# Wait counts of the two-tile depthwise convolution on the vector engine, and the scratch output of the second RMS norm

A Trainium2 kernel in raw Bass, reviewed for correctness before it was run.

## The reference

~~~python
import math
import jax, jax.numpy as jnp
from jax import lax
import numpy as np
D_MODEL = 1024
BATCH = 1
SEQ = 256
DEPTH = 1
D_CONV = D_MODEL
CONV_WIDTH = 31
N_HEADS = 8
HEAD_DIM = 64
V_DIM = 2 * HEAD_DIM
ROT_DIM = HEAD_DIM // 4
ROPE_THETA = 500000.0
Q_BLOCK = 128
QK_W = N_HEADS * 2 * HEAD_DIM
V_W = N_HEADS * V_DIM
N_EXPERTS = 32
TOP_K = 4
D_FF = D_MODEL
SWIGLU_ALPHA = 1.702
SWIGLU_LIMIT = 7.0
EPS = 1e-6
IN_COLS = 2 * D_CONV + 2 * QK_W + V_W + 2 * D_MODEL
kernel_name = 'hybrid_conformer_diffattn_moe_block'
def rms_norm(x, g):
    xf = x.astype(jnp.float32)
    y = xf * lax.rsqrt(jnp.mean(xf * xf, axis=-1, keepdims=True) + EPS)
    return (y * g.astype(jnp.float32)).astype(x.dtype)
def layer_norm(x, g, b):
    xf = x.astype(jnp.float32)
    mu = jnp.mean(xf, axis=-1, keepdims=True)
    var = jnp.mean(jnp.square(xf - mu), axis=-1, keepdims=True)
    y = (xf - mu) * lax.rsqrt(var + EPS)
    return (y * g.astype(jnp.float32) + b.astype(jnp.float32)).astype(x.dtype)
def rope_tables(positions):
    inv = ROPE_THETA ** (-jnp.arange(0, ROT_DIM, 2, dtype=jnp.float32) / ROT_DIM)
    ang = positions.astype(jnp.float32)[..., None] * inv
    return jnp.cos(ang)[:, :, None, None, :], jnp.sin(ang)[:, :, None, None, :]
def partial_rope(t, cos, sin):
    rot, rest = t[..., :ROT_DIM], t[..., ROT_DIM:]
    x1, x2 = rot[..., :ROT_DIM // 2], rot[..., ROT_DIM // 2:]
    rot = jnp.concatenate([x1 * cos - x2 * sin, x2 * cos + x1 * sin], axis=-1)
    return jnp.concatenate([rot.astype(t.dtype), rest], axis=-1)
def conformer_conv(u_glu, conv_w, conv_b, ln_g, ln_b, w_out, b_out):
    a, gt = jnp.split(u_glu, 2, axis=-1)
    u = a * jax.nn.sigmoid(gt)
    u = lax.conv_general_dilated(
        u, conv_w[:, None, :], window_strides=(1,),
        padding=[(CONV_WIDTH - 1, 0)],
        dimension_numbers=('NWC', 'WIO', 'NWC'),
        feature_group_count=D_CONV) + conv_b
    u = jax.nn.silu(layer_norm(u, ln_g, ln_b))
    return u @ w_out + b_out
def diff_attention(q, k, v, lam, lam_init, subln_g):
    B, S = q.shape[0], q.shape[1]
    nb = S // Q_BLOCK
    scale = HEAD_DIM ** -0.5
    qb = q.reshape(B, nb, Q_BLOCK, N_HEADS, 2, HEAD_DIM).transpose(1, 0, 2, 3, 4, 5)
    k_pos = jnp.arange(S)
    def block(args):
        qi, i = args
        s = jnp.einsum('bqhcd,bkhcd->bhcqk', qi, k,
                       preferred_element_type=jnp.float32) * scale
        q_pos = i * Q_BLOCK + jnp.arange(Q_BLOCK)
        causal = k_pos[None, :] <= q_pos[:, None]
        p = jax.nn.softmax(jnp.where(causal, s, -jnp.inf), axis=-1)
        a = p[:, :, 0] - lam * p[:, :, 1]
        return jnp.einsum('bhqk,bkhe->bqhe', a.astype(v.dtype), v)
    o = lax.map(block, (qb, jnp.arange(nb)))
    o = o.transpose(1, 0, 2, 3, 4).reshape(B, S, N_HEADS, V_DIM)
    o = rms_norm(o, subln_g) * (1.0 - lam_init)
    return o.reshape(B, S, V_W)
def mixer(h, cos, sin, w_in, conv_w, conv_b, conv_ln_g, conv_ln_b, w_conv_out, b_conv_out,
          q_norm_g, k_norm_g, lambda_q1, lambda_k1, lambda_q2, lambda_k2, lam_init,
          subln_g, w_attn_out, b_gate, w_o):
    B, S = h.shape[0], h.shape[1]
    u = h @ w_in
    c0 = 2 * D_CONV
    u_conv, q, k, v, g = jnp.split(
        u, [c0, c0 + QK_W, c0 + 2 * QK_W, c0 + 2 * QK_W + V_W], axis=-1)
    y_conv = conformer_conv(u_conv, conv_w, conv_b, conv_ln_g, conv_ln_b, w_conv_out, b_conv_out)
    q = partial_rope(rms_norm(q.reshape(B, S, N_HEADS, 2, HEAD_DIM), q_norm_g), cos, sin)
    k = partial_rope(rms_norm(k.reshape(B, S, N_HEADS, 2, HEAD_DIM), k_norm_g), cos, sin)
    v = v.reshape(B, S, N_HEADS, V_DIM)
    lam = (jnp.exp(jnp.sum(lambda_q1 * lambda_k1).astype(jnp.float32))
           - jnp.exp(jnp.sum(lambda_q2 * lambda_k2).astype(jnp.float32)) + lam_init)
    y_attn = diff_attention(q, k, v, lam, lam_init, subln_g) @ w_attn_out
    g_conv, g_attn = jnp.split(jax.nn.sigmoid(g + b_gate), 2, axis=-1)
    return (g_conv * y_conv + g_attn * y_attn) @ w_o
def moe(h, w_router, b_router, w_up, b_up, w_down, b_down):
    B, S, D = h.shape
    t = h.reshape(B * S, D)
    logits = (t @ w_router + b_router).astype(jnp.float32)
    top_vals, top_idx = lax.top_k(logits, TOP_K)
    wts = jax.nn.softmax(top_vals, axis=-1)
    combine = jnp.sum(jax.nn.one_hot(top_idx, N_EXPERTS, dtype=jnp.float32) * wts[..., None],
                      axis=1).astype(t.dtype)
    y = jnp.zeros_like(t)
    for e in range(N_EXPERTS):
        gu = t @ w_up[e] + b_up[e]
        glu = jnp.minimum(gu[:, 0::2], SWIGLU_LIMIT)
        lin = jnp.clip(gu[:, 1::2], -SWIGLU_LIMIT, SWIGLU_LIMIT)
        act = glu * jax.nn.sigmoid(SWIGLU_ALPHA * glu) * (lin + 1.0)
        y = y + combine[:, e:e + 1] * (act @ w_down[e] + b_down[e])
    return y.reshape(B, S, D)
def setup_inputs(seed: int = 0) -> dict:
    key = jax.random.key(seed)
    ks = jax.random.split(key, 32)
    f32 = jnp.float32
    L = DEPTH
    def nrm(k, shape, scale):
        return jax.random.normal(k, shape, f32) * scale
    return {
        'x': nrm(ks[0], (BATCH, SEQ, D_MODEL), 1.0),
        'c': nrm(ks[1], (BATCH, D_MODEL), 1.0),
        'positions': (jnp.arange(SEQ, dtype=jnp.int32)[None, :]
                      + jax.random.randint(ks[2], (BATCH, 1), 0, 1024, dtype=jnp.int32)),
        'w_ada': nrm(ks[3], (L, D_MODEL, 6 * D_MODEL), 0.5 * D_MODEL ** -0.5),
        'b_ada': nrm(ks[4], (L, 6 * D_MODEL), 0.02),
        'norm1_g': 1.0 + nrm(ks[5], (L, D_MODEL), 0.1),
        'w_in': nrm(ks[6], (L, D_MODEL, IN_COLS), D_MODEL ** -0.5),
        'conv_w': nrm(ks[7], (L, CONV_WIDTH, D_CONV), CONV_WIDTH ** -0.5),
        'conv_b': nrm(ks[8], (L, D_CONV), 0.02),
        'conv_ln_g': 1.0 + nrm(ks[9], (L, D_CONV), 0.1),
        'conv_ln_b': nrm(ks[10], (L, D_CONV), 0.02),
        'w_conv_out': nrm(ks[11], (L, D_CONV, D_MODEL), D_CONV ** -0.5),
        'b_conv_out': nrm(ks[12], (L, D_MODEL), 0.02),
        'q_norm_g': 1.0 + nrm(ks[13], (L, HEAD_DIM), 0.1),
        'k_norm_g': 1.0 + nrm(ks[14], (L, HEAD_DIM), 0.1),
        'lambda_q1': nrm(ks[15], (L, HEAD_DIM), 0.1),
        'lambda_k1': nrm(ks[16], (L, HEAD_DIM), 0.1),
        'lambda_q2': nrm(ks[17], (L, HEAD_DIM), 0.1),
        'lambda_k2': nrm(ks[18], (L, HEAD_DIM), 0.1),
        'subln_g': 1.0 + nrm(ks[19], (L, V_DIM), 0.1),
        'w_attn_out': nrm(ks[20], (L, V_W, D_MODEL), V_W ** -0.5),
        'b_gate': nrm(ks[21], (L, 2 * D_MODEL), 0.02),
        'w_o': nrm(ks[22], (L, D_MODEL, D_MODEL), D_MODEL ** -0.5),
        'norm2_g': 1.0 + nrm(ks[23], (L, D_MODEL), 0.1),
        'w_router': nrm(ks[24], (L, D_MODEL, N_EXPERTS), D_MODEL ** -0.5),
        'b_router': nrm(ks[25], (L, N_EXPERTS), 0.01),
        'w_up': nrm(ks[26], (L, N_EXPERTS, D_MODEL, 2 * D_FF), D_MODEL ** -0.5),
        'b_up': nrm(ks[27], (L, N_EXPERTS, 2 * D_FF), 0.02),
        'w_down': nrm(ks[28], (L, N_EXPERTS, D_FF, D_MODEL), D_FF ** -0.5),
        'b_down': nrm(ks[29], (L, N_EXPERTS, D_MODEL), 0.02),
    }
def reference(x, c, positions, w_ada, b_ada, norm1_g, w_in, conv_w, conv_b, conv_ln_g, conv_ln_b,
              w_conv_out, b_conv_out, q_norm_g, k_norm_g, lambda_q1, lambda_k1, lambda_q2, lambda_k2,
              subln_g, w_attn_out, b_gate, w_o, norm2_g, w_router, b_router, w_up, b_up, w_down, b_down):
    cos, sin = rope_tables(positions)
    c_act = jax.nn.silu(c)
    for l in range(DEPTH):
        lam_init = 0.8 - 0.6 * math.exp(-0.3 * l)
        mod = (c_act @ w_ada[l] + b_ada[l])[:, None, :]
        shift1, scale1, gate1, shift2, scale2, gate2 = jnp.split(mod, 6, axis=-1)
        h = rms_norm(x, norm1_g[l]) * (1.0 + scale1) + shift1
        x = x + gate1 * mixer(h, cos, sin, w_in[l], conv_w[l], conv_b[l], conv_ln_g[l], conv_ln_b[l],
                              w_conv_out[l], b_conv_out[l], q_norm_g[l], k_norm_g[l],
                              lambda_q1[l], lambda_k1[l], lambda_q2[l], lambda_k2[l], lam_init,
                              subln_g[l], w_attn_out[l], b_gate[l], w_o[l])
        h = rms_norm(x, norm2_g[l]) * (1.0 + scale2) + shift2
        x = x + gate2 * moe(h, w_router[l], b_router[l], w_up[l], b_up[l], w_down[l], b_down[l])
    return x
_drawn_inputs = setup_inputs
def setup_inputs(seed=0):
    import zlib
    import numpy as np
    out = dict(_drawn_inputs(seed))
    spreads = {}
    factors = {'conv_b': 6.231,
     'conv_ln_g': 3.539,
     'conv_ln_b': 8.0,
     'b_conv_out': 6.887,
     'q_norm_g': 4.637,
     'k_norm_g': 5.349,
     'lambda_q1': 6.327,
     'lambda_k1': 8.0,
     'lambda_q2': 6.476,
     'lambda_k2': 8.0,
     'subln_g': 2.964,
     'b_gate': 8.0,
     'b_router': 4.571,
     'b_up': 8.0,
     'b_down': 8.0}
    for name, (base, spread) in spreads.items():
        noise = np.random.default_rng([zlib.crc32(name.encode()), seed]).standard_normal(out[name].shape)
        drawn = base * np.exp(spread * noise) if base else spread * noise
        out[name] = __import__('jax').numpy.asarray(drawn.astype(out[name].dtype))
    for name, factor in factors.items():
        out[name] = (out[name] * factor).astype(out[name].dtype)
    return out
~~~

## The kernel before

This version failed with a data race:

~~~text
RaceCondition: Single-core race (core 0)
READ(conv_acc) without proper synchronization with prior op WRITE(conv_acc) which is DVE instruction #106, but this READ is only synchronized with DVE instructions through #105.
Prior Instruction I-979 : DVE TensorScalarPtr wait:S[dve_step]>=91 out=[dt.float32@conv_acc_set+256:[[2048, 128], [1, 256]]] in=[dt.float32@u_conv_set+315:[[2288, 128], [1, 256]], dt.float32@convw_set+61:[[256, 128], [1, 1]], dt.float32@conv_acc_set+256:[[2048, 128], [1, 256]]] op0=AluOpType.mult reverse0=False op1=AluOpType.add reverse1=False apply_transpose=False is_tensor_scalar_addr=False is_scalar_tensor_tensor=True is_tensor_tensor_scan=False negate_second_output=False  update:S[dve_step]++1
Current Instruction I-983 : DVE TensorScalarPtr wait:S[dve_step]>=92 out=[dt.float32@conv_acc_set+256:[[2048, 128], [1, 256]]] in=[dt.float32@u_conv_set+316:[[2288, 128], [1, 256]], dt.float32@convw_set+62:[[256, 128], [1, 1]], dt.float32@conv_acc_set+256:[[2048, 128], [1, 256]]] op0=AluOpType.mult reverse0=False op1=AluOpType.add reverse1=False apply_transpose=False is_tensor_scalar_addr=False is_scalar_tensor_tensor=True is_tensor_tensor_scan=False negate_second_output=False  update:S[conv_done]++1
~~~

Parts that the change does not touch are left out, as marked.

~~~python
from contextlib import ExitStack
import concourse.bass as bass
from concourse import mybir
F32 = mybir.dt.float32
BF16 = mybir.dt.bfloat16
I32 = mybir.dt.int32
U32 = mybir.dt.uint32
ALU = mybir.AluOpType
ACT = mybir.ActivationFunctionType
AX = mybir.AxisListType.X
P = 128
T = 256
TT = T // P
D = 1024
KD = D // P
NB = 512
HEADS = 8
HD = 64
VD = 128
ROT = 16
HALF = ROT // 2
THETA = 500000.0
TAPS = 31
PAD = TAPS - 1
EXPERTS = 32
TOPK = 4
SLOTS = 64
UCOLS = 64
EPS = 1e-6
PARTS = 5
MEAN_AT, VAR_AT = 2, 4
ALPHA = 1.702
LIMIT = 7.0
LAM_INIT = 0.2
SUBLN = 1.0 - LAM_INIT
BLOCKF = KD * NB
RING = 6
NSLOT = 12
SLOTF = 2 * D
MASKED = -1e30
UNROUTED = -4096.0
TWO_PI = 6.283185307179586
TWO_PI_HI = 6.28125
TWO_PI_MID = 0.0019350051879882812
TWO_PI_LO = 3.0199159819567e-07
ROUND = 12582912.0
PI_F = 3.1415925
def build(nc, x, c, positions, w_ada, b_ada, norm1_g, w_in, conv_w, conv_b, conv_ln_g, conv_ln_b,
# ... lines 49 to 51 left out
    with ctx:
        def sb(name, shape, dt=F32):
            return ctx.enter_context(nc.sbuf_tensor(name, shape, dt))
        def sem(name):
            return ctx.enter_context(nc.semaphore(name))
        W = sb("weights", [P, RING * BLOCKF])
        x_tok = sb("x_tok", [P, TT, D])
        buf_c = sb("buf_c", [P, TT, D])
        buf_d = sb("buf_d", [P, KD, T])
# ... lines 61 to 64 left out
        v_tok = sb("v_tok", [P, TT, D])
        gates = sb("gates", [P, TT, 2 * D])
        h1, q_tok = buf_c, buf_c
        oT = buf_c[:, :, :].rearrange("p a b -> p (a b)").rearrange("p (k t) -> p k t", k=KD)
# ... lines 69 to 77 left out
        combT, rankT, routedT = (buf_k[0:EXPERTS, 1, T * i:T * i + T] for i in range(3))
        early = gates[:, :, :].rearrange("p a b -> p (a b)")
        ada_bias = early[:, 0:3 * NB].rearrange("p (g n) -> p g n", g=3)
        g1_rows = early[:, 3 * NB:4 * NB]
        convw_rows = early[0:TAPS, 4 * NB:6 * NB]
        col_rows = early[0:32, 6 * NB:6 * NB + P]
        lam_in = early[:, 3200:3456].rearrange("p (i e) -> p i e", i=4)
# ... lines 85 to 87 left out
        qk_sq = early[:, 4 * NB:5 * NB]
        h2 = gates[:, 0, :].rearrange("p (t d) -> p t d", t=TT)
        h2T = gates[:, 1, :].rearrange("p (k t) -> p k t", k=KD)
        area_q = buf_d[:, :, :].rearrange("p a b -> p (a b)")
        area_k = u_conv[:, :, :].rearrange("p a b -> p (a b)")
# ... lines 93 to 133 left out
        eps = sb("eps", [P, 1])
        ssq = sb("ssq", [P, 16])
        rstd = sb("rstd", [P, 16])
        qk_ss = sb("qk_ss", [P, 2, 8])
# ... lines 138 to 163 left out
        PS = [ctx.enter_context(nc.psum_tensor(f"bank{i}", [P, NB], F32)) for i in range(8)]
        UP = [PS[0], PS[1]]
        DOWN, TR = PS[2], PS[3]
        Y = [[PS[4], PS[5]], [PS[6], PS[7]]]
# ... lines 168 to 180 left out
        glu_sig, qk_ready, rope_ready, rope_arg = (sem(n) for n in ("glu_sig", "qk_ready", "rope_ready", "rope_arg"))
        act_step, dve_step, x_ssq = sem("act_step"), sem("dve_step"), sem("x_ssq")
        sc_full, s_max, exp_done, pa_ready, aT_ready, o_ready, v_ready = (
            sem(n) for n in ("sc_full", "s_max", "exp_done", "pa_ready", "aT_ready", "o_ready", "v_ready"))
# ... lines 185 to 230 left out
        SHIFT = (RING - len(blocks)) % RING
# ... lines 232 to 257 left out
        HT_USE = use_of["h1T", 0]
        CONV_USE = use_of["conv", 0]
        QK_USE = use_of["qk", 0]
        V_USE = use_of["v", 0]
        QKT_USE = use_of["qkT", 0]
        ADA_USE = [use_of["ada", 0], use_of["ada", 1]]
        YC_USE = use_of["y_conv", 0]
        OT_USE = use_of["oT", 0]
        YA_USE = use_of["y_attn", 0]
        MT_USE = use_of["mixT", 0]
        WO_USE = use_of["w_o", 0]
        H2T_USE = [use_of["h2T", i] for i in range(4)]
        LG_USE = [use_of["logits", i] for i in range(TT)]
        RT_USE = use_of["routing", 0]
        CNT_USE = use_of["counts", 0]
        END_USE = use_of["ends", 0]
        UN_USE = use_of["units", 0]
        MEAN_USE, VAR_USE = use_of["mean", 0], use_of["var", 0]
# ... lines 276 to 303 left out
        def _(sp):
# ... lines 305 to 311 left out
            for n, src in enumerate(blocks):
                if n == 3:
                    sp.dma_start(x_tok[:], x[0].rearrange("(t p) d -> p t d", p=P)).then_inc(in_x, 16)
                if n >= RING:
                    sp.wait_ge(*used[n - RING])
                sp.dma_start(blk(n), src).then_inc(blk_full[place(n)], 16)
            def load_unit(e, wait):
                for i in range(NSLOT):
                    wait(i)
                    pair = 2 * P * (i % 4)
                    if i < 8:
                        col = D * (i // 4)
                        src = w_up[0, e, pair:pair + 2 * P, col:col + D]
                    else:
                        src = w_down[0, e, pair:pair + 2 * P, :]
                    if not isinstance(e, int):
# ... lines 328 to 332 left out
            with sp.Fori(1, loads) as n:
                e = sp.value_load(unit_i[0:1, bass.ds(n + UCOLS, 1)], min_val=0, max_val=EXPERTS - 1)
                before = sp.value_load(unit_i[0:1, bass.ds(n + 2 * UCOLS, 1)], min_val=0, max_val=46)
                def slot_used(i):
                    if i % 4 == 3:
                        sp.wait_ge((up_done[0], up_done[1], down_done)[i // 4], before + 1)
                    else:
                        sp.wait_ge(w_free, before * 9 + 3 * (i // 4) + i % 4 + 1)
                load_unit(bass.ds(e, 1), slot_used)
            for tt in range(TT):
                sp.wait_ge(out_ready, 2 * tt + 2)
                sp.dma_start(out[0, tt * P:(tt + 1) * P, :], x_tok[:, tt, :]).then_inc(stored, 16)
            sp.wait_ge(stored, 32)
        @block.gpsimd
        def _(pool):
# ... lines 348 to 410 left out
            for piece in range(3):
                src = b_up[0, :, D * piece:D * piece + D] if piece < 2 else b_down[0]
                dst = ebias[:, D * piece:D * piece + D]
                for q in range(3):
# ... lines 415 to 422 left out
        MADE = 1 + 1 + 4 + 1 + 1 + 1 + 2 + 1 + TT + (1 + 2) + (1 + 3) + 1 + 1 + 1 + HALF + 1
        @block.scalar
        def _(act_e):
# ... lines 426 to 438 left out
                load(qk_g[:, i, :], w.to_broadcast([P, HD]), in_small)
            for tt in range(TT):
                load(pos_i[:, tt:tt + 1], positions[0, tt * P:(tt + 1) * P].rearrange("(p o) -> p o", o=1), in_small)
            load(br_b[:], b_router.to_broadcast([P, EXPERTS]), in_bias)
            for q in range(3):
                load(bias_f[32 * q:32 * q + 4, :], b_gate[0].rearrange("(i n) -> i n", n=NB), in_rowsb)
                load(bias_f[32 * q + 4:32 * q + 6, :], b_conv_out[0].rearrange("(i n) -> i n", n=NB), in_rowsb)
            for gi in range(4):
                load(ada_bias[32 * gi:32 * gi + 32, 1:3, :],
                     b_ada[0:1, :].rearrange("o (g i n) -> o g i n", g=3, i=4)[:, 1:3, gi, :].to_broadcast([32, 2, NB]), in_rows2)
            act_e.wait_ge(in_x, 16)
            for tt in range(TT):
                s.activation(buf_k[:, tt, :], x_tok[:, tt, :], ACT.Square, accum_out=ssq[:, tt:tt + 1]).then_inc(x_ssq, 1)
            act_e.wait_ge(x_ssq, TT)
            act_e.wait_ge(zeroed, 1)
            s.activation(rstd[:, 0:TT], ssq[:, 0:TT], ACT.Sqrt, scale=1.0 / D, bias=eps[:]).then_inc(x_ssq, 1)
            for i in range(4):
                full(act_e, HT_USE + i)
                s.copy(h1T[:, 4 * (i % 2):4 * (i % 2) + 4, P * (i // 2):P * (i // 2) + P],
                       bank(HT_USE + i)[:, :].rearrange("p (k t) -> p k t", k=4)).then_inc(bank_free[(HT_USE + i) % 4], 1)
            act_e.wait_ge(rope_arg, 1)
            s.activation(rope[:, 6:8, :, :].rearrange("p a t j -> p (a t j)"),
                         rope[:, 4:6, :, :].rearrange("p a t j -> p (a t j)"), ACT.Sin).then_inc(rope_ready, 1)
            act_e.wait_ge(lam_arg, 1)
            s.activation(lam[:, 2:4], lam[:, 0:2], ACT.Exp).then_inc(lam_arg, 1)
            for k in range(KD):
                full(act_e, CONV_USE + k)
                if k >= 2:
                    act_e.wait_ge(bank_free[(CONV_USE + k - 2) % 4], (CONV_USE + k - 2) // 4 + 1)
                s.activation(sg_conv[:, k % 2, :], bank(CONV_USE + k)[:, T:2 * T], ACT.Sigmoid).then_inc(glu_sig, 1)
            for i in range(8):
                full(act_e, QK_USE + i)
                if i:
                    act_e.wait_ge(qk_ready, 2 * i - 1)
                s.activation(qk_sq, bank(QK_USE + i)[:, :], ACT.Square).then_inc(glu_sig, 1)
                act_e.wait_ge(qk_ready, 2 * i + 1)
                s.activation(qk_ss[:, 1, :], qk_ss[:, 0, :], ACT.Sqrt, scale=1.0 / HD, bias=eps[:]).then_inc(glu_sig, 1)
            act_e.wait_ge(bias_step, PARTS)
            for i in range(4):
                full(act_e, V_USE + i)
                s.copy(v_tok[:, i % 2, NB * (i // 2):NB * (i // 2) + NB], bank(V_USE + i)[:, :]).then_inc(
                    bank_free[(V_USE + i) % 4], 1)
            for i in range(8):
                full(act_e, QKT_USE + i)
                dst = (qT if i < 4 else kT)[:, 2 * (i % 4):2 * (i % 4) + 2, :]
                s.copy(dst, bank(QKT_USE + i)[:, :].rearrange("p (h t) -> p h t", h=2)).then_inc(
                    bank_free[(QKT_USE + i) % 4], 1)
            def attended(h):
                use = aT_use(h)
                full(act_e, use)
                s.copy(aT[:], bank(use)[:, 0:384]).then_inc(bank_free[use % 4], 1)
                use = o_use(h)
                full(act_e, use)
                for tt in range(TT):
                    s.activation(qk_junk[:, P * tt:P * tt + P], bank(use)[:, P * tt:P * tt + P], ACT.Square,
                                 accum_out=ssq[:, tt * 8 + h:tt * 8 + h + 1]).then_inc(o_ready, 1)
            for h in range(HEADS):
                par = h % 2
                act_e.wait_ge(s_max, h + 1)
                for part in range(2):
                    sc = PS[4 + 2 * par + part]
                    for blk_q, (a, b) in enumerate(((0, P), (P, 3 * P))):
                        at = 2 * blk_q + part
                        s.activation(pr[:, par, part, a:b], sc[:, a:b], ACT.Exp, scale=HD ** -0.5,
                                     bias=smax[:, par, at:at + 1], accum_out=ssum[:, par, at:at + 1]).then_inc(exp_done, 1)
                use = gate_use(h)
                full(act_e, use)
                s.copy(gates[:, h % 2, NB * (h // 2):NB * (h // 2) + NB], bank(use)[:, :]).then_inc(bank_free[use % 4], 1)
                if h:
                    attended(h - 1)
                if h == MEAN_AT + 1:
                    act_e.wait_ge(bank_free[MEAN_USE % 4], MEAN_USE // 4 + 1)
                    s.activation(u_conv[:, :, 0:T], conv_acc[:], ACT.Square).then_inc(csq_ready, 1)
                if h == VAR_AT:
                    full(act_e, VAR_USE)
                    s.copy(ln_std[:], bank(VAR_USE)[:, 0:T]).then_inc(bank_free[VAR_USE % 4], 1)
            attended(HEADS - 1)
            act_e.wait_ge(o_ready, 2 * HEADS)
            s.activation(rstd[:], ssq[:], ACT.Sqrt, scale=1.0 / VD, bias=eps[:]).then_inc(o_ready, 1)
            act_e.wait_ge(bank_free[VAR_USE % 4], VAR_USE // 4 + 1)
            s.activation(ln_std[:], ln_std[:], ACT.Sqrt, scale=1.0 / D, bias=eps[:]).then_inc(var_std, 1)
            for tt in range(TT):
                s.activation(gates[:, tt, :], gates[:, tt, :], ACT.Sigmoid).then_inc(gate_ready, 1)
            for i in range(4):
                full(act_e, OT_USE + i)
                s.activation(oT[:, 4 * (i % 2):4 * (i % 2) + 4, P * (i // 2):P * (i // 2) + P],
                             bank(OT_USE + i)[:, :].rearrange("p (k t) -> p k t", k=4), ACT.Copy,
                             scale=cols[:, 25:26]).then_inc(bank_free[(OT_USE + i) % 4], 1)
            act_e.wait_ge(ln_ready, 1)
            for k in range(KD):
                s.activation(u_conv[:, k, 0:T], conv_acc[:, k, :], ACT.Sigmoid, scale=cols[:, 8 + k:9 + k],
                             bias=cols[:, 16 + k:17 + k]).then_inc(sw_sig, 1)
            for i in range(4):
                full(act_e, MT_USE + i)
                s.copy(mixT[:, 4 * (i % 2):4 * (i % 2) + 4, P * (i // 2):P * (i // 2) + P],
                       bank(MT_USE + i)[:, :].rearrange("p (k t) -> p k t", k=4)).then_inc(bank_free[(MT_USE + i) % 4], 1)
            load(wr, w_router[0].rearrange("(k p) e -> p k e", p=P), in_moe)
            load(norm2_b, norm2_g.to_broadcast([P, D]), in_norm2)
            for tt in range(TT):
                act_e.wait_ge(x1_ready, 2 * tt + 2)
                s.activation(gates[:, tt, D:2 * D], x_tok[:, tt, :], ACT.Square, accum_out=ssq[:, tt:tt + 1]).then_inc(x_ssq, 1)
                act_e.wait_ge(x_ssq, TT + 2 + 2 * tt)
                s.activation(rstd[:, tt:tt + 1], ssq[:, tt:tt + 1], ACT.Sqrt, scale=1.0 / D, bias=eps[:]).then_inc(x_ssq, 1)
                for i in (2 * tt, 2 * tt + 1):
                    use = H2T_USE[i]
                    full(act_e, use)
                    s.copy(h2T[:, 4 * (i % 2):4 * (i % 2) + 4, P * tt:P * tt + P],
                           bank(use)[:, :].rearrange("p (k t) -> p k t", k=4)).then_inc(bank_free[use % 4], 1)
            act_e.wait_ge(lg_ready, 1)
            s.activation(tw[:], topf[:], ACT.Exp).then_inc(tw_ready, 1)
            act_e.wait_ge(units_ready, 2)
            count = act_e.value_load(unit_i[0:1, 3 * UCOLS:3 * UCOLS + 1], min_val=TOPK, max_val=47)
            act_e.wait_ge(gathered, 1)
            s.copy(xgT, UP[0][:, :].rearrange("p (k s) -> p k s", k=KD)).then_inc(xg_ready, 1)
            with act_e.Fori(0, count) as u:
                def keep_act(a):
                    act_e.wait_ge(t_done[a], u + 1)
                    s.copy(actT[:, a, :, :], TR[:, T * a:T * a + T].rearrange("p (j s) -> p j s", j=2)).then_inc(
                        actT_ready[a], 1)
                act_e.wait_ge(glu_ready[0], u + 1)
                s.activation(sg, glu, ACT.Sigmoid, scale=ALPHA).then_inc(sg_ready[0], 1)
                keep_act(0)
                act_e.wait_ge(glu_ready[1], u + 1)
                s.activation(sg, glu, ACT.Sigmoid, scale=ALPHA).then_inc(sg_ready[1], 1)
                act_e.wait_ge(gathered, u + 2)
                s.copy(xgT, UP[0][:, :].rearrange("p (k s) -> p k s", k=KD)).then_inc(xg_ready, 1)
                keep_act(1)
                act_e.wait_ge(ct_done, u + 1)
                s.copy(Cmb, TR[:, 0:T]).then_inc(cmb_ready, 1)
                act_e.wait_ge(down_done, u + 1)
                s.copy(oe, DOWN[:, :]).then_inc(oe_ready, 1)
        @block.vector
        def _(dve):
            v = nc.vector
            n = 0
            def step(ins):
                nonlocal n
                n += 1
                ins.then_inc(dve_step, 1)
                dve.wait_ge(dve_step, n)
            step(v.memset(eps[:], EPS))
            step(v.memset(bias_f, 0.0))
            v.memset(col_rows, 0.0).then_inc(zeroed, 1)
            dve.wait_ge(act_step, 1)
            v.tensor_tensor(c_act[:], c_sig[:].unsqueeze(2).to_broadcast([P, KD, 32]),
                            cT[:].unsqueeze(2).to_broadcast([P, KD, 32]), ALU.mult).then_inc(c_ready, 1)
            dve.wait_ge(x_ssq, TT + 1)
            step(v.reciprocal(rstd[:, 0:TT], rstd[:, 0:TT]))
            dve.wait_ge(in_rows, 16 * 6)
            dve.wait_ge(ada_done, 4)
            step(v.tensor_tensor(modrow, PS[4][:, :], ada_bias[:, 0, :], ALU.add))
            v.scalar_tensor_tensor(modrow[64:128, :], modrow[64:128, :], 1.0, g1_rows[64:128, :], ALU.add,
                                   ALU.mult).then_inc(modrow_ready, 1)
            dve.wait_ge(bc_done, 1)
            for tt in range(TT):
                for i in range(2):
                    hs = h1[:, tt, NB * i:NB * i + NB]
                    step(v.scalar_tensor_tensor(hs, x_tok[:, tt, NB * i:NB * i + NB], rstd[:, tt:tt + 1],
                                                PS[6 + i][:, :], ALU.mult, ALU.mult))
                    v.tensor_tensor(hs, hs, PS[4 + i][:, :], ALU.add).then_inc(h1_ready, 1)
            dve.wait_ge(colsT_done, 1)
            step(v.tensor_copy(convw[:, :, 0:TAPS], PS[4][:, 0:KD * TAPS].rearrange("p (k w) -> p k w", k=KD)))
            step(v.tensor_copy(cols[:, 0:25], PS[5][:, 0:25]))
            v.tensor_scalar(cols[:, 25:26], cols[:, 24:25], SUBLN, None, ALU.mult).then_inc(cols_ready, 1)
            dve.wait_ge(cols_ready, 1)
            dve.wait_ge(in_small, 16 * 8)
            dve.wait_ge(made, MADE)
            step(v.tensor_copy(pos_f[:], pos_i[:]))
            ang = rope[:, 0, :, :]
            for tt in range(TT):
                step(v.tensor_scalar(rope[:, 0, tt, :], inv_f[:], pos_f[:, tt:tt + 1], None, ALU.mult))
            for k, (turn, add) in enumerate(((0.25, TWO_PI / 4), (0.0, 0.0))):
                r, t = rope[:, 4 + k, :, :], rope[:, 1, :, :]
                step(v.tensor_scalar(t, ang, 1.0 / TWO_PI, turn, ALU.mult, ALU.add))
                step(v.tensor_scalar(t, t, ROUND, None, ALU.add))
                step(v.tensor_scalar(t, t, -ROUND, None, ALU.add))
                step(v.scalar_tensor_tensor(r, t, -TWO_PI_HI, ang, ALU.mult, ALU.add))
                step(v.scalar_tensor_tensor(r, t, -TWO_PI_MID, r, ALU.mult, ALU.add))
                step(v.scalar_tensor_tensor(r, t, -TWO_PI_LO, r, ALU.mult, ALU.add))
                step(v.tensor_scalar(r, r, add, None, ALU.add))
                ins = v.tensor_scalar(r, r, PI_F, -PI_F, ALU.min, ALU.max)
                if k == 0:
                    step(ins)
                else:
                    ins.then_inc(rope_arg, 1)
            for i in range(2):
                step(v.tensor_tensor(lam_in[:, 2 * i, :], lam_in[:, 2 * i, :], lam_in[:, 2 * i + 1, :], ALU.mult))
                ins = v.tensor_reduce(lam[:, i:i + 1], lam_in[:, 2 * i, :], axis=AX, op=ALU.add)
                if i == 0:
                    step(ins)
                else:
                    ins.then_inc(lam_arg, 1)
            dve.wait_ge(lam_arg, 2)
            step(v.tensor_tensor(lam[:, 4:5], lam[:, 3:4], lam[:, 2:3], ALU.subtract))
            step(v.tensor_scalar(lam[:, 5:6], lam[:, 4:5], -LAM_INIT, None, ALU.add))
            def ada_row(gi):
                use = ADA_USE[gi]
                dve.wait_ge(in_rows2, 64)
                full(dve, use)
                v.tensor_tensor(modrow2[:, gi, :], bank(use)[:, :], ada_bias[:, 1 + gi, :], ALU.add).then_inc(bank_free[use % 4], 1)
            def glu_tile(k):
                use = CONV_USE + k
                dve.wait_ge(glu_sig, k + 1)
                v.tensor_tensor(u_conv[:, k, PAD:PAD + T], bank(use)[:, 0:T], sg_conv[:, k % 2, :],
                                ALU.mult).then_inc(bank_free[use % 4], 1)
            def conv(pair, w0, w1):
                nonlocal n
                tiles = (2 * pair, 2 * pair + 1)
                if w0 == 0:
                    for k in tiles:
                        dve.wait_ge(bank_free[(CONV_USE + k) % 4], (CONV_USE + k) // 4 + 1)
                for w in range(w0, w1):
                    for k in tiles:
                        acc = conv_acc[:, k, :]
                        if w == 0:
                            ins = v.tensor_scalar(acc, u_conv[:, k, 0:T], convw[:, k, 0:1], cols[:, k:k + 1], ALU.mult, ALU.add)
                        else:
                            dve.wait_ge(dve_step, n if w == w0 else n - 1)
                            ins = v.scalar_tensor_tensor(acc, u_conv[:, k, w:w + T], convw[:, k, w:w + 1], acc,
                                                         ALU.mult, ALU.add)
                        if w < TAPS - 1:
                            n += 1
                            ins.then_inc(dve_step, 1)
                        else:
                            ins.then_inc(conv_done, 1)
            glu_tile(0)
            glu_tile(1)
            conv(0, 0, 16)
            glu_tile(2)
            conv(0, 16, TAPS)
            glu_tile(3)
            glu_tile(4)
            conv(1, 0, 16)
            glu_tile(5)
            conv(1, 16, TAPS)
            glu_tile(6)
            glu_tile(7)
            ada_row(0)
            conv(2, 0, 16)
            dve.wait_ge(rope_ready, 1)
            for i in range(8):
                use = QK_USE + i
                tt, col, which = i % 2, NB * ((i // 2) % 2), i // 4
                dst = (q_tok, k_tok)[which][:, tt, col:col + NB].rearrange("p (g e) -> p g e", g=8)
                dve.wait_ge(glu_sig, KD + 2 * i + 1)
                v.tensor_reduce(qk_ss[:, 0, :], qk_sq.rearrange("p (g e) -> p g e", g=8), axis=AX,
                                op=ALU.add).then_inc(qk_ready, 1)
                dve.wait_ge(glu_sig, KD + 2 * i + 2)
                step(v.reciprocal(qk_ss[:, 1, :], qk_ss[:, 1, :]))
                if i == 0:
                    dve.wait_ge(bank_full[3], 1)
                v.tensor_tensor(dst, bank(use)[:, :].rearrange("p (g e) -> p g e", g=8),
                                qk_ss[:, 1, :].unsqueeze(2).to_broadcast([P, 8, HD]), ALU.mult).then_inc(bank_free[use % 4], 1)
                dve.wait_ge(bank_free[use % 4], use // 4 + 1)
                step(v.tensor_tensor(dst, dst, qk_g[:, which, :].unsqueeze(1).to_broadcast([P, 8, HD]), ALU.mult))
                cos = rope[:, 6, tt, :].unsqueeze(1).to_broadcast([P, 8, HALF])
                sin = rope[:, 7, tt, :].unsqueeze(1).to_broadcast([P, 8, HALF])
                x1, x2 = dst[:, :, 0:HALF], dst[:, :, HALF:ROT]
                v.tensor_tensor(rot[:, 0, :, :], x1, cos, ALU.mult)
                v.tensor_tensor(rot[:, 1, :, :], x2, sin, ALU.mult)
                v.tensor_tensor(rot[:, 2, :, :], x2, cos, ALU.mult)
                step(v.tensor_tensor(rot[:, 3, :, :], x1, sin, ALU.mult))
                v.tensor_tensor(x1, rot[:, 0, :, :], rot[:, 1, :, :], ALU.subtract)
                v.tensor_tensor(x2, rot[:, 2, :, :], rot[:, 3, :, :], ALU.add).then_inc(qk_ready, 1)
                if i == 0:
                    conv(2, 16, TAPS)
                if i >= 3:
                    conv(3, 4 * (i - 3), 4 * (i - 2))
            ada_row(1)
            def keep_o(h):
                use = o_use(h)
                if h == 0:
                    full(dve, QKT_USE + 7)
                dve.wait_ge(o_ready, 2 * h + 2)
                v.tensor_copy(o_tok[:, :, VD * h:VD * h + VD],
                              bank(use)[:, 0:2 * VD].rearrange("p (t e) -> p t e", t=2)).then_inc(bank_free[use % 4], 1)
            for h in range(HEADS):
                par = h % 2
                dve.wait_ge(sc_full, h + 1)
                for blk_q, (a, b) in enumerate(((0, P), (P, 3 * P))):
                    for part in range(2):
                        at = 2 * blk_q + part
                        ins = v.tensor_reduce(smax[:, par, at:at + 1], PS[4 + 2 * par + part][:, a:b], axis=AX, op=ALU.max)
                step(ins)
                v.tensor_scalar(smax[:, par, :], smax[:, par, :], -(HD ** -0.5), None, ALU.mult).then_inc(s_max, 1)
                if h < 2:
                    conv(3, (20, 26)[h], (26, TAPS)[h])
                dve.wait_ge(exp_done, 4 * h + 4)
                step(v.reciprocal(srec[:], ssum[:, par, :]))
                step(v.tensor_scalar(srec[:].rearrange("p (b c) -> p b c", c=2)[:, :, 1],
                                     srec[:].rearrange("p (b c) -> p b c", c=2)[:, :, 1], lam[:, 5:6], None, ALU.mult))
                if h:
                    full(dve, aT_use(h - 1))
                for blk_q, (a, b) in enumerate(((0, P), (P, 3 * P))):
                    step(v.tensor_scalar(pa[:, a:b], pr[:, par, 0, a:b], srec[:, 2 * blk_q:2 * blk_q + 1], None, ALU.mult))
                    ins = v.scalar_tensor_tensor(pa[:, a:b], pr[:, par, 1, a:b], srec[:, 2 * blk_q + 1:2 * blk_q + 2],
                                                 pa[:, a:b], ALU.mult, ALU.add)
                ins.then_inc(pa_ready, 1)
                if h:
                    keep_o(h - 1)
                if h == MEAN_AT:
                    full(dve, MEAN_USE)
                    v.scalar_tensor_tensor(conv_acc[:], bank(MEAN_USE)[:, 0:T].unsqueeze(1).to_broadcast([P, KD, T]),
                                           -1.0 / D, conv_acc[:], ALU.mult, ALU.add).then_inc(bank_free[MEAN_USE % 4], 1)
            keep_o(HEADS - 1)
            dve.wait_ge(o_ready, 2 * HEADS + 1)
            dve.wait_ge(bank_free[o_use(HEADS - 1) % 4], o_use(HEADS - 1) // 4 + 1)
            step(v.reciprocal(rstd[:], rstd[:]))
            v.tensor_tensor(o_tok[:].rearrange("p t (h e) -> p (t h) e", h=HEADS),
                            o_tok[:].rearrange("p t (h e) -> p (t h) e", h=HEADS),
                            rstd[:].unsqueeze(2).to_broadcast([P, 16, VD]), ALU.mult).then_inc(on_ready, 1)
            dve.wait_ge(var_std, 1)
            step(v.reciprocal(ln_std[:], ln_std[:]))
            v.tensor_tensor(conv_acc[:], conv_acc[:], ln_std[:].unsqueeze(1).to_broadcast([P, KD, T]),
                            ALU.mult).then_inc(ln_ready, 1)
            dve.wait_ge(gate_ready, TT)
            def gated_attn(i):
                full(dve, YA_USE + i)
                ga = gates[:, i % 2, D + NB * (i // 2):D + NB * (i // 2) + NB]
                v.tensor_tensor(ga, ga, bank(YA_USE + i)[:, :], ALU.mult).then_inc(bank_free[(YA_USE + i) % 4], 1)
            gated_attn(0)
# ... lines 760 to 766 left out
            for i in range(4):
                full(dve, YC_USE + i)
                m = gates[:, i % 2, NB * (i // 2):NB * (i // 2) + NB]
                ga = gates[:, i % 2, D + NB * (i // 2):D + NB * (i // 2) + NB]
                v.tensor_tensor(m, m, bank(YC_USE + i)[:, :], ALU.mult).then_inc(bank_free[(YC_USE + i) % 4], 1)
                dve.wait_ge(bank_free[(YC_USE + i) % 4], (YC_USE + i) // 4 + 1)
# ... lines 773 to 777 left out
            for tt in range(TT):
                for half in range(2):
# ... lines 780 to 783 left out
                    dve.wait_ge(bank_free[use % 4], use // 4 + 1)
                    v.tensor_tensor(x_tok[:, tt, cs], x_tok[:, tt, cs], buf_k[:, 0, cs], ALU.add).then_inc(x1_ready, 1)
                dve.wait_ge(x_ssq, TT + 3 + 2 * tt)
                step(v.reciprocal(rstd[:, tt:tt + 1], rstd[:, tt:tt + 1]))
                step(v.scalar_tensor_tensor(h2[:, tt, :], x_tok[:, tt, :], rstd[:, tt:tt + 1], modb[:, 2, :],
                                            ALU.mult, ALU.mult))
                v.tensor_tensor(h2[:, tt, :], h2[:, tt, :], modb[:, 1, :], ALU.add).then_inc(h2_ready, 1)
# ... lines 791 to 825 left out
            for k in range(1, T // SLOTS):
                ins = v.scalar_tensor_tensor(ecol[e, 1:2], ecol[e, 0:1], float(SLOTS * k), ecol[e, 1:2], ALU.is_gt, ALU.add)
                if k < T // SLOTS - 1:
                    step(ins)
                else:
                    ins.then_inc(m_ready, 1)
            full(dve, END_USE)
# ... lines 833 to 861 left out
            PER_UNIT = 4
# ... lines 863 to 887 left out
            for tt in range(TT):
                for i in range(2):
# ... lines 890 to 892 left out
                    dve.wait_ge(y_gated, k + 1)
                    v.tensor_tensor(x_tok[:, tt, cs], x_tok[:, tt, cs], buf_k[:, tt, cs], ALU.add).then_inc(out_ready, 1)
        @block.tensor
        def _(pe):
# ... lines 897 to 922 left out
            for k in range(KD):
                t.transpose(PS[4][:, TAPS * k:TAPS * k + TAPS], convw_rows[:, P * k:P * k + P], ident[0:TAPS, 0:TAPS])
            t.transpose(PS[5][:, 0:32], col_rows[:, :], ident[0:32, 0:32]).then_inc(colsT_done, 1)
            for i in range(4):
# ... lines 927 to 937 left out
            def proj(use, lhsT, tt, n, bias=None):
# ... lines 939 to 941 left out
                for k in range(KD):
                    ins = t.matmul(bank(use)[:, :], lhsT[:, k, P * tt:P * tt + P], blk(n)[:, k, :],
                                   start=(k == 0 and bias is None), stop=(k == KD - 1))
                ins.then_inc(bank_full[use % 4], 1)
            def ada_rows(gi):
# ... lines 947 to 950 left out
                for i in range(4):
                    for k in range(KD):
                        ins = t.matmul(bank(use)[32 * i:32 * i + 32, :], c_act[:, k, :], blk(ADA0[gi] + i)[:, k, :],
                                       start=(k == 0), stop=(k == KD - 1))
                    ins.then_inc(*((ada_done, 1) if i < 3 else (bank_full[use % 4], 1)))
            ada_rows(0)
            for i in range(8):
# ... lines 958 to 965 left out
            for i in range(8):
# ... lines 967 to 969 left out
                col = 2 * (i % 4)
                pe.wait_ge(qk_ready, 16 if i >= 4 else 8)
                for hh in range(2):
                    for tt in range(TT):
# ... lines 974 to 1045 left out
            for i in range(4):
                use = MT_USE + i
                fill(pe, use)
                for k in range(4):
                    kk = 4 * (i % 2) + k
                    ins = t.transpose(bank(use)[:, P * k:P * k + P], gates[:, i // 2, P * kk:P * kk + P], ident[:])
                ins.then_inc(bank_full[use % 4], 1)
            for i in range(4):
# ... lines 1054 to 1118 left out
            def gather():
                for k in range(KD):
                    for tt in range(TT):
                        for i, part in enumerate(h2_parts):
                            ins = t.matmul(UP[0][:, SLOTS * k:SLOTS * k + SLOTS], part[:, tt, P * k:P * k + P],
                                           pick[:, tt, :], start=(tt == 0 and i == 0), stop=(tt == TT - 1 and i == 2))
                ins.then_inc(gathered, 1)
            def combine():
# ... lines 1127 to 1139 left out
            with pe.Fori(0, count) as u:
# ... lines 1141 to 1145 left out
                def up(a):
                    bias(UP[a], D * a)
                    for k in range(KD):
# ... lines 1149 to 1151 left out
                        for i in range(2):
                            ins = t.matmul(UP[a][SLOTS * i:SLOTS * i + SLOTS, :], xgT[:, k, :],
                                           wslot(slot)[:, k % 2, NB * i:NB * i + NB], start=False, stop=(k == KD - 1))
                        if k % 2 and k < KD - 1:
                            ins.then_inc(w_free, 1)
                    return ins
                def down(a):
                    if a == 0:
                        bias(DOWN, 2 * D)
                    for k in range(4):
# ... lines 1162 to 1164 left out
                        for i in range(2):
                            ins = t.matmul(DOWN[SLOTS * i:SLOTS * i + SLOTS, :],
                                           actT[:, a, k % 2, SLOTS * (k // 2):SLOTS * (k // 2) + SLOTS],
                                           wslot(slot)[:, k % 2, NB * i:NB * i + NB],
                                           start=False, stop=(a == 1 and k == 3))
                        if k == 1 or (k == 3 and a == 0):
                            ins.then_inc(w_free, 1)
                    return ins
# ... lines 1173 to 1200 left out
_INS = ['x', 'c', 'positions', 'w_ada', 'b_ada', 'norm1_g', 'w_in', 'conv_w', 'conv_b', 'conv_ln_g', 'conv_ln_b',
        'w_conv_out', 'b_conv_out', 'q_norm_g', 'k_norm_g', 'lambda_q1', 'lambda_k1', 'lambda_q2', 'lambda_k2',
        'subln_g', 'w_attn_out', 'b_gate', 'w_o', 'norm2_g', 'w_router', 'b_router', 'w_up', 'b_up', 'w_down', 'b_down']
def kernel(**inputs):
# ... lines 1205 to 1209 left out
    for name in _INS:
        a = _np.ascontiguousarray(inputs[name])
        arrays[f"in_{name}"] = a
        args.append(nc.dram_tensor(f"in_{name}", a.shape, mybir.dt.from_np(a.dtype), kind="ExternalInput").ap())
    args.append(nc.dram_tensor("out_0", (1, T, D), F32, kind="ExternalOutput").ap())
# ... lines 1215 to 1218 left out
~~~

## The change

The convolution runs two channel tiles as interleaved accumulation chains, so within a chunk each tap after the first waits only for its own tile's previous tap and overlaps with the other tile. The last tap signals `conv_done` instead of `dve_step`, so the second tile's last tap now waits for the full step count. The throwaway squares of the second RMS norm go to the upper half of `gates[:, 0]` for both token tiles. That space later receives the second tile's `h2`, so `h2T` in `gates[:, 1]` is left alone.

~~~diff
--- before.py
+++ after.py
@@ -535,9 +535,9 @@
             load(wr, w_router[0].rearrange("(k p) e -> p k e", p=P), in_moe)
             load(norm2_b, norm2_g.to_broadcast([P, D]), in_norm2)
             for tt in range(TT):
                 act_e.wait_ge(x1_ready, 2 * tt + 2)
-                s.activation(gates[:, tt, D:2 * D], x_tok[:, tt, :], ACT.Square, accum_out=ssq[:, tt:tt + 1]).then_inc(x_ssq, 1)
+                s.activation(gates[:, 0, D:2 * D], x_tok[:, tt, :], ACT.Square, accum_out=ssq[:, tt:tt + 1]).then_inc(x_ssq, 1)
                 act_e.wait_ge(x_ssq, TT + 2 + 2 * tt)
                 s.activation(rstd[:, tt:tt + 1], ssq[:, tt:tt + 1], ACT.Sqrt, scale=1.0 / D, bias=eps[:]).then_inc(x_ssq, 1)
                 for i in (2 * tt, 2 * tt + 1):
                     use = H2T_USE[i]
@@ -652,9 +652,9 @@
                         acc = conv_acc[:, k, :]
                         if w == 0:
                             ins = v.tensor_scalar(acc, u_conv[:, k, 0:T], convw[:, k, 0:1], cols[:, k:k + 1], ALU.mult, ALU.add)
                         else:
-                            dve.wait_ge(dve_step, n if w == w0 else n - 1)
+                            dve.wait_ge(dve_step, n if w == w0 or (w == TAPS - 1 and k == tiles[1]) else n - 1)
                             ins = v.scalar_tensor_tensor(acc, u_conv[:, k, w:w + T], convw[:, k, w:w + 1], acc,
                                                          ALU.mult, ALU.add)
                         if w < TAPS - 1:
                             n += 1
~~~

## The check

The check is the build for the chip, then a run in the instruction-level simulator with its race detector on. The run must end, and the outputs must be finite and agree with the reference within bounds. The ways it can end:

A. it passes
B. a data race: two accesses to the same memory (SBUF, PSUM or DRAM) that nothing orders, a PSUM bank conflict among them
C. a semaphore race: a wait that different increments can meet, or an increment or clear that is not ordered with a wait and can change what the wait sees
D. deadlock or hang: instructions wait on each other for ever, whether the build finds the cycle, the simulator stops, or the run times out
E. NaN or inf turns up in an output or on the way
F. wrong values: finite, but they differ from the reference by more than the check allows
G. a read of memory that was never written or still holds another tile's data, or an access out of bounds
H. the build refuses the kernel: no space, an operand or instruction that the hardware rules do not allow, or a check of the builder such as low-precision accumulation
I. the chip stops the program with an error

## The review, before the run

**Convolution chain.** Tap (w, k) reads and writes `conv_acc[:, k, :]`, which tap (w-1, k) wrote on the same engine. The Trainium skill, "VectorE: DVE Perf Modes", says that engine order alone does not make such a read safe, so the semaphore count must cover the producer.

- Middle taps, first tile: the last two counted steps are (w-1, t0) and (w-1, t1), so `n - 1` covers (w-1, t0).
- Middle taps, second tile: (w, t0) has raised `n`, so `n - 1` covers (w-1, t1).
- First tap of a resumed chunk (w0 = 16, 4, 8, 12, 16, 20, 26): the wait is the full `n`. Uncounted work in between, such as `glu_tile`, cannot spoil it.
- Last tap, first tile: the trace gives n = 93, where (29, t0) is step 92 and (29, t1) is step 93. Waiting for 92 is right.
- Last tap, second tile: (30, t0) raises `conv_done` and leaves n at 93. The old wait was 92; the new one is 93, which is (29, t1).

The new wait cannot hang, because all `n` increments belong to instructions already issued on this queue. The condition `w == TAPS - 1 and k == tiles[1]` holds once per pair, so all four pairs get it. `conv_done` still totals 8. Pair 3 covers taps 0–20 in the QK loop, then 20–26 and 26–31 at heads 0 and 1, so no tap is missed or repeated.

**Inputs of the chain.** `conv` waits on `bank_free` for both tiles when `w0 == 0`, which orders it behind the matching `glu_tile`. `convw` and `cols` are ordered by `step` and `cols_ready`. The mean subtraction follows `full(dve, MEAN_USE)`. The scalar engine's square into `u_conv` waits for the mean bank's release, which comes after every tap.

**Scratch squares.** `h2T` is all of `gates[:, 1, :]`. Its k = 4..7 part is columns 1024–2047, which the old output for tt = 1 overwrote after tt = 0's transposes had been copied there. The new target is `h2[:, 1, :]`.

- Earlier contents: `gates[:, 0, D:2*D]` held the gated attention product, last read by the vector engine. `act_e.wait_ge(x1_ready, 2 * tt + 2)` follows those reads in that engine's order.
- tt = 0 against tt = 1, both on the scalar engine: the wait for `x_ssq` at 4 already covers the first square.
- Square of tt = 1 against the write of `h2[:, 1, :]`: `x_ssq` runs 3 (start), 4, 5, 6, 7. The scalar engine waits for 6 before its Sqrt, and the vector engine waits for TT+3+2 = 7. The real data therefore lands after the scratch.
- tt = 0 processing uses `gates[:, 0, 0:D]`, which is disjoint. The mix transposes read only columns 0..D-1 and finish before `w_o`.

**Neighbouring work.** `qk_sq` reuses `gates[:, 1, 0:512]`, and the scalar engine waits for `qk_ready` 2i+1 before it goes on. The gate copy at h = 1 comes after the last reduce. `ada_bias` slices 1 and 2 are consumed by `ada_row(0)` and `ada_row(1)` before the copies at h = 2 and h = 4, which sit behind `s_max`. The `rot` reuses are covered by later `step` waits, and the `qk_ss` reuses by later `step`, `glu_sig` and `qk_ready` waits. The in-place gate sigmoid follows `act_e.wait_ge(o_ready, 2 * HEADS)`. `sg_conv` is guarded by the k-2 bank release. No wait cycle appears among the visible instructions.

**Numerics and shapes.** Each tile keeps its own tap order. The squares' output is discarded and keeps its [P, 1024] shape.

**Least trust.** The earlier run stopped at the first pair's final tap, so nothing later in simulated time has been exercised by that run. The `gates` overlays from the heads loop to `h2`, `h2T` and routing deserve the least trust. Some alias definitions and the PE order are left out, so a further overlap there could show up as a race or wrong values. The visible accesses close.

Chances: A 0.62, B 0.14, C 0.03, D 0.04, E 0.01, F 0.10, G 0.03, H 0.02, I 0.01.

Forecast: A

## The result

The version passed the check.

## Why

**The convolution's last tap.** The earlier run decides this place. The failing read used `u_conv_set+316` and `convw_set+62`. The `u_conv` row of 2288 elements is 8 tiles of 286, so offset 316 is tile 1, tap 30. Offset 62 with 32 weights per tile says the same. The prior write at 315 and 61 is tile 1, tap 29.

That write waited for 91, which was `n - 1`, so `n` was 92 before it and 93 after it. Tap 30 of tile 0 then raised `conv_done`, not `dve_step`, and left `n` at 93. Tap 30 of tile 1 waited for 92 and missed its producer by one.

The new condition `n if w == w0 or (w == TAPS - 1 and k == tiles[1]) else n - 1` makes it wait for 93. The other counts need no change:

- For a middle tap, `n - 1` is the same tile's previous tap.
- For tile 0's last tap, 92 is its own tap 29.

A wait of `n + 1` would have hung, because no further `dve_step` increment precedes it. A wait of `n` everywhere would have been correct, but each middle tap would then wait for the other tile's tap. The pass covers all four pairs, where the earlier run stopped at the first pair's last tap.

**The scratch squares.** `h2T` is the whole of `gates[:, 1, :]`, with 256 tokens for each k. Columns 1024 to 2047 are k = 4 to 7. With the old output the trip tt = 1 would have written squares there, over the token columns 0 to 127 that the trip tt = 0 had copied. The tt = 1 copies refill only columns 128 to 255. Wrong values or a race could have followed; not run, since the earlier version stopped before this point.

The new target is `gates[:, 0, D:2*D]`, which is `h2[:, 1, :]`. Counts on `x_ssq` keep its writers apart. It stands at 3 after the first norm. The two trips raise it to 4, 5, 6 and 7, and the scalar engine waits for 4 and 6 before each Sqrt.

- The second square starts after the first has finished.
- The vector engine writes the real `h2[:, 1, :]` only after `dve.wait_ge(x_ssq, TT + 3 + 2 * tt)`, which is 7 for tt = 1.

If that last wait were two lower, 5 would be met after the first trip. The scratch square could then land on live `h2`; not run.

**Older contents of the target.** The gated attention product there is used in the mixing loop. `act_e.wait_ge(x1_ready, 2 * tt + 2)` comes after the residual add, which the vector engine issues after that loop. Part of the loop is left out, so here the clean race detector carries part of the argument.

**What is not settled.** One passing run does not separate the two edits. The failing trace shows that the old wait was too low, so some change there was needed. The need for the second rests on reading the aliases, and the tensor engine's reads of `h2T` are left out.

## On a chip

The simulator pass does not show that the chip's ScalarE results stay within the bounds, and no chip run is shown. The skill page "ScalarE: Activation LUTs" gives measured errors of up to 165 ULP for exp and 58 for sqrt on inputs from 1 to 2, and says that each function is a table approximation. The margin of the check is not shown, so how much room such errors have is open.

## The review in hindsight

The forecast was right. The deciding step was the recount of the last tap from the failing trace: "leaves n at 93. The old wait was 92; the new one is 93, which is (29, t1)". The review also checked that the condition holds once per pair and that the new wait asks for no increment still to come.

The second deciding step was to map `gates[:, 1, D:2*D]` onto k = 4 to 7 of `h2T`, and then to run `x_ssq` through 3, 4, 5, 6, 7 for the new target. That showed that the old target lay over columns already copied, and why the new one is ordered.

One step was brief but right. The claim that `x1_ready` follows the earlier reads "in that engine's order" is about a scalar-engine wait on a later vector instruction's completion. The tool message counts such a wait as covering the vector instructions up to the one that raised the semaphore ("synchronized with DVE instructions through #105"). The page's warning about same-engine reads after writes concerns a consumer with no wait, which is another case. Part of the mixing loop is left out, so its reads could not all be checked. The 0.14 for a race was reasonable, since the earlier run never reached the later phases.

## What to carry to other kernels

When interleaved chains share one step counter and the last link signals a different semaphore, recount the wait of every link after that switch. With two chains, a lag of one rests on the other chain's link in between raising the counter. When a throwaway output goes into a reused buffer, list every view of that buffer by column range and find the waits that put the scratch write after the last read of what is already there and before the next live write. A run that stops at a race says nothing about later phases, so those must be read afresh.
